# Convolution, gated feed-forward and differential-attention trunk with split-precision matmuls

A Trainium2 kernel in Tile, and a series of changes to it. Each change is traced through the code, then its result is given.

The kernel runs a convolution block, two gated feed-forward blocks, two gated projection blocks and one differential attention block over 512 tokens of 1024 features, held as eight tiles `h[c]`. Most matmul operands are split into a rounded part `hi` and a remainder `lo`, and `mm3` adds three products into one PSUM accumulator. In the convolution the 31 taps of each chunk are shared out: TensorE applies the first ones with diagonal matrices into an `sc` tile, ScalarE and GpSimd add a second range into `pacc`, and VectorE adds the rest onto the `sc` tile. Tiles share a fixed number of slots per tag, and a slot passes on only when every recorded access to its tile is done. Semaphores are generated from the recorded reads and writes of each tile.

## The inputs

The reference program's inputs, by name, type and shape:

~~~text
x: float32 [1, 512, 1024]
p: float32 [2, 1, 512, 256]
conv_norm_g: float32 [1, 1024]
conv_w_pw1: float32 [1, 1024, 2048]
conv_b_pw1: float32 [1, 2048]
conv_dw_w: float32 [1, 31, 1024]
conv_dw_b: float32 [1, 1024]
conv_ln_g: float32 [1, 1024]
conv_ln_b: float32 [1, 1024]
conv_w_pw2: float32 [1, 1024, 1024]
conv_b_pw2: float32 [1, 1024]
attn_norm_g: float32 [1, 1024]
attn_w_qkv: float32 [1, 1024, 3072]
attn_q_norm_g: float32 [1, 64]
attn_k_norm_g: float32 [1, 64]
attn_lambda_q1: float32 [1, 64]
attn_lambda_k1: float32 [1, 64]
attn_lambda_q2: float32 [1, 64]
attn_lambda_k2: float32 [1, 64]
attn_sub_norm_g: float32 [1, 128]
attn_w_o: float32 [1, 1024, 1024]
rel_bias: float32 [32, 8]
ffn_norm_g: float32 [2, 1024]
ffn_w_gate: float32 [2, 1024, 2816]
ffn_w_up: float32 [2, 1024, 2816]
ffn_w_down: float32 [2, 2816, 1024]
ple_norm_g: float32 [2, 1024]
ple_w_gate: float32 [2, 1024, 1024]
ple_w_proj: float32 [2, 256, 1024]
~~~

## The kernel

This version passes the check below.

~~~python
import math
from contextlib import ExitStack
import numpy as np
import concourse.bass as bass
import concourse.tile as tile
from concourse import mybir
from concourse._compat import with_exitstack
from concourse.masks import make_identity
F32 = mybir.dt.float32
F32R = mybir.dt.float32r
AF = mybir.ActivationFunctionType
ALU = mybir.AluOpType
AX = mybir.AxisListType
PSUM = bass.MemoryType.PSUM
DRAM = bass.MemoryType.DRAM
P = 128
S = 512
D = 1024
NC = D // P
NH = 8
DH = 64
KW = 31
DFF = 2816
FC = DFF // P
PARTS = [(0, 8), (8, 8), (16, 6)]
EPS = 1e-6
LAMBDA_INIT = 0.8 - 0.6 * math.exp(-0.3 * 1)
NEG = -1.0e30
RW = 640
VEC = {}
_at = 0
for _n, _c in (
    ("conv_g", 8), ("b_pw1", 16), ("dw_b", 8), ("ln_g", 8), ("ln_b", 8), ("b_pw2", 8),
    ("attn_g", 8), ("ffn_g0", 8), ("ffn_g1", 8), ("ple_g0", 8), ("ple_g1", 8),
    ("sub_g", 1), ("q_g", 1), ("k_g", 1), ("dw_w", 8 * KW),
):
    VEC[_n] = (_at, _c)
    _at += _c
NV = _at
N_PW1, N_PROJ, N_PW2, N_PLE, N_V, N_QK, N_WO = 16, 2, 8, 8, 8, 16, 8
N_FFN = sum(2 * n + NC for _, n in PARTS)
PE_TAPS = (4, 4, 4, 5, 5, 5, 8, 10)
POOL_TAPS = (11, 11, 11, 11, 11, 11, 10, 9)
@with_exitstack
def trunk(ctx, tc, xT, pT, wts, vec, rel, onehot, lamv, out):
    nc = tc.nc
    V, A, G, T = nc.vector, nc.scalar, nc.gpsimd, nc.tensor
    pool = ctx.enter_context(tc.tile_pool(name="sb", bufs=1))
    psum = ctx.enter_context(tc.tile_pool(name="ps", bufs=1, space=PSUM))
    dram = ctx.enter_context(tc.tile_pool(name="dr", bufs=1, space=DRAM))
    uid = [0]
    def sb(shape, tag, bufs, dt=F32):
        uid[0] += 1
        return pool.tile(shape, dt, tag=tag, name=f"{tag}_{uid[0]}", bufs=bufs)
    def ps(tag, bufs, shape=(P, S)):
        uid[0] += 1
        return psum.tile(list(shape), F32, tag=tag, name=f"{tag}_{uid[0]}", bufs=bufs)
    mm = lambda: ps("mm", 4)
    sc = lambda: ps("sc", 2)
    tp = lambda: ps("tp", 2)
    wk = lambda dt=F32, shape=(P, S): sb(list(shape), "wk", 4, dt)
    big = lambda dt=F32, shape=(P, S): sb(list(shape), "big", 5, dt)
    f = lambda ap: ap.bitcast(F32)
    vt = sb([P, NV], "vec", 1)
    nc.scalar.dma_start(vt, vec)
    def col(name, i=0):
        a, _ = VEC[name]
        return vt[:, a + i : a + i + 1]
    ident = sb([P, P], "ident", 1)
    make_identity(nc, ident)
    ones = sb([P, P], "ones", 1)
    V.memset(ones, 1.0)
    ones2 = sb([P, 2], "ones2", 1, F32R)
    V.tensor_copy(ones2, ones[:, 0:2])
    mhalf = sb([P, 8], "mhalf", 1)
    V.memset(mhalf, -0.5)
    wnext = [0]
    def weight(n=1024):
        i = wnext[0]
        wnext[0] += 1
        raw = sb([P, 1024], "wraw", 2)
        nc.sync.dma_start(raw[:, :n], wts[i, :, :n])
        hi = sb([P, 1024], "whi", 4, F32R)
        lo = sb([P, 1024], "wlo", 4, F32R)
        A.copy(hi[:, :n], raw[:, :n])
        V.tensor_tensor(lo[:, :n], raw[:, :n], f(hi[:, :n]), ALU.subtract)
        return hi, lo
    def mm3(acc, a, b, first, last):
        (ah, al), (bh, bl) = a, b
        T.matmul(acc, al, bh, start=first, stop=False)
        T.matmul(acc, ah, bl, start=False, stop=False)
        T.matmul(acc, ah, bh, start=False, stop=last)
    def wpart(w, k):
        return tuple(t[:, k * P : (k + 1) * P] for t in w)
    def both(t):
        return t[0], t[1]
    h = [sb([P, S], f"h{c}", 1) for c in range(NC)]
    def split_scaled(src, scale, hi, lo):
        A.activation(hi, src, AF.Copy, scale=scale)
        V.scalar_tensor_tensor(lo, src, scale, f(hi), ALU.mult, ALU.subtract)
    class Norm:
        def __init__(self, g, acc_engine=None):
            self.g, self.u, self.acc = g, [], sb([P, S], "acc", 1)
            self.eng = acc_engine or G
        def chunk(self, c):
            hi = sb([P, S], f"A{2 * c}", 1, F32R)
            lo = sb([P, S], f"A{2 * c + 1}", 1, F32R)
            split_scaled(h[c], col(self.g, c), hi, lo)
            self.u.append((hi, lo))
            if c == 0:
                A.activation(self.acc, h[c], AF.Square)
            else:
                sq = wk()
                A.activation(sq, h[c], AF.Square)
                self.eng.tensor_tensor(self.acc, self.acc, sq, ALU.add)
        def columns(self):
            sh, sl = wk(F32R), wk(F32R)
            A.copy(sh, self.acc)
            V.tensor_tensor(sl, self.acc, f(sh), ALU.subtract)
            t = tp()
            for b in range(4):
                o = t[:, 2 * b : 2 * b + 2]
                T.matmul(o, sh[:, b * P : (b + 1) * P], ones2, start=True, stop=False)
                T.matmul(o, sl[:, b * P : (b + 1) * P], ones2, start=False, stop=True)
            return rsqrt_cols(t[:, 0:8:2], 4, 1.0 / D)
        def rows(self):
            r = sb([P, S], "rb", 1)
            A.copy(r, to_rows(self.columns()))
            return r
    def rsqrt_cols(src, n, inv):
        v = sb([P, 8], "v8", 2)
        V.tensor_scalar(v[:, :n], src, inv, EPS, ALU.mult, ALU.add)
        r = sb([P, 8], "r8", 2)
        G.tensor_tensor(r[:, :n], v[:, :n], mhalf[:, :n], ALU.pow)
        return r[:, :n]
    def to_rows(r):
        dg = wk()
        V.tensor_tensor(
            dg.rearrange("p (b t) -> p b t", b=4),
            ident.unsqueeze(1).to_broadcast([P, 4, P]),
            r.unsqueeze(2).to_broadcast([P, 4, P]),
            ALU.mult,
        )
        t = tp()
        T.matmul(t, ones, dg, start=True, stop=True)
        return t
    norm = Norm("conv_g", V)
    pairs = []
    for c in range(NC):
        nc.scalar.dma_start(h[c], xT[c])
        if c == 0:
            pairs.append((weight(), weight()))
    for c in range(NC):
        norm.chunk(c)
    NPE = max(PE_TAPS)
    dwh = sb([P, NC, NPE], "dwh", 1, F32R)
    dwl = sb([P, NC, NPE], "dwl", 1, F32R)
    dww = vt[:, VEC["dw_w"][0] : VEC["dw_w"][0] + NC * KW].rearrange("p (c j) -> p c j", c=NC)[:, :, 0:NPE]
    A.copy(dwh, dww)
    V.tensor_tensor(dwl, dww, f(dwh), ALU.subtract)
    def pfeatures(layer):
        raw = sb([P, 1024], "C0", 2)
        nc.scalar.dma_start(raw, pT[layer])
        hi, lo = sb([P, 1024], "C1", 2, F32R), sb([P, 1024], "C2", 2, F32R)
        A.copy(hi, raw)
        V.tensor_tensor(lo, raw, f(hi), ALU.subtract)
        return hi, lo
    def project(ph, m, w, o):
        acc = mm()
        for k in range(2):
            mm3(
                acc,
                wpart(w, 2 * (m % 4) + k),
                tuple(t[:, k * S : (k + 1) * S] for t in ph),
                k == 0,
                k == 1,
            )
        A.copy(o, acc)
        return o
    y = []
    PAD = KW - 1
    ups = {}
    accs = {}
    rb = None
    tmean = None
    def half(w):
        acc = mm()
        for k in range(NC):
            mm3(acc, wpart(w, k), norm.u[k], k == 0, k == NC - 1)
        return acc
    def wt(c, j):
        return col("dw_w", c * KW + j)
    def pe_taps(c):
        up = ups[c]
        acc = accs[c] = sc()
        uh = sb([P, S + PAD], "wth", 2, F32R)
        ul = sb([P, S + PAD], "wtl", 2, F32R)
        A.copy(uh, up)
        V.tensor_tensor(ul, up, f(uh), ALU.subtract)
        for j in range(PE_TAPS[c]):
            dg = sb([P, 4, P], "bias", 2, F32R)
            dh, dl = dg[:, 0], dg[:, 1]
            A.activation(dh, ident, AF.Copy, scale=f(dwh[:, c, j : j + 1]))
            A.activation(dl, ident, AF.Copy, scale=f(dwl[:, c, j : j + 1]))
            mm3(
                acc, (dh, dl), (uh[:, j : j + S], ul[:, j : j + S]),
                j == 0, j == PE_TAPS[c] - 1,
            )
    def other_taps(c):
        up, acc = ups[c], accs[c]
        tap = lambda j: up[:, j : j + S]
        a, b = PE_TAPS[c], PE_TAPS[c] + POOL_TAPS[c]
        pacc = wk()
        for j in range(a, b):
            if j == a:
                A.activation(pacc, tap(j), AF.Identity, scale=wt(c, j), bias=col("dw_b", c))
            else:
                pr = big()
                A.activation(pr, tap(j), AF.Copy, scale=wt(c, j))
                G.tensor_tensor(pacc, pacc, pr, ALU.add)
        for j in range(b, KW):
            V.scalar_tensor_tensor(acc, tap(j), wt(c, j), acc, ALU.mult, ALU.add)
        yc = sb([P, S], f"B{c}", 1)
        V.tensor_tensor(yc, acc, pacc, ALU.add)
        y.append(yc)
    def mean(c):
        T.matmul(tmean, ones, y[c], start=(c == 0), stop=(c == NC - 1))
    for c in range(NC):
        wa, wg = pairs[c]
        if c + 1 < NC:
            pairs.append((weight(), weight()))
        pg = half(wg)
        if c > 0:
            pe_taps(c - 1)
        pa = half(wa)
        if c == 0:
            rb = norm.rows()
            tmean = tp()
        tg, ta = big(), big()
        V.tensor_tensor(tg, pg, rb, ALU.mult)
        A.activation(tg, tg, AF.Sigmoid, bias=col("b_pw1", 8 + c))
        V.tensor_tensor(ta, pa, rb, ALU.mult)
        up = ups[c] = sb([P, S + PAD], f"C{c % 4}", 2)
        G.memset(up[:, :PAD], 0.0)
        V.scalar_tensor_tensor(up[:, PAD:], ta, col("b_pw1", c), tg, ALU.add, ALU.mult)
        if c > 0:
            other_taps(c - 1)
        if c > 1:
            mean(c - 2)
    pe_taps(NC - 1)
    mean(NC - 2)
    other_taps(NC - 1)
    mean(NC - 1)
    tvar = sc()
    for c in range(NC):
        V.scalar_tensor_tensor(y[c], tmean, -1.0 / D, y[c], ALU.mult, ALU.add)
        sq = wk()
        A.activation(sq, y[c], AF.Square)
        T.matmul(tvar, ones, sq, start=(c == 0), stop=(c == NC - 1))
    vs = sb([P, 8], "v8", 2)
    junk = wk()
    for b in range(4):
        V.tensor_tensor_reduce(
            out=junk[:, b * P : (b + 1) * P], in0=tvar[:, b * P : (b + 1) * P], in1=ident,
            scale=1.0, scalar=0.0, op0=ALU.mult, op1=ALU.add, accum_out=vs[:, b : b + 1],
        )
    lrow = to_rows(rsqrt_cols(vs[:, 0:4], 4, 1.0 / D))
    pp = []
    scr1 = dram.tile([NC, P, S], F32, tag="pp1", name="pp1")
    for layer in range(2):
        ph = pfeatures(layer)
        for m in range(NC):
            if m % 4 == 0:
                w = weight()
            if layer == 0:
                pp.append(project(ph, m, w, sb([P, S], f"D{m}", 1)))
            else:
                nc.scalar.dma_start(scr1[m], project(ph, m, w, big()))
    z = []
    for c in range(NC):
        V.tensor_tensor(y[c], y[c], lrow, ALU.mult)
        A.activation(y[c], y[c], AF.Silu, scale=col("ln_g", c), bias=col("ln_b", c))
        hi = sb([P, S], f"A{2 * c}", 1, F32R)
        lo = sb([P, S], f"A{2 * c + 1}", 1, F32R)
        A.copy(hi, y[c])
        V.tensor_tensor(lo, y[c], f(hi), ALU.subtract)
        z.append((hi, lo))
    def linear(n_in, src, consume, group0=1):
        m = 0
        while m < NC:
            g = group0 if m == 0 else 1
            ws = [weight(n_in * P) for _ in range(g)]
            accs = [mm() for _ in range(g)]
            for k in range(n_in):
                for w_, a_ in zip(ws, accs):
                    mm3(a_, wpart(w_, k), src[k], k == 0, k == n_in - 1)
            for i in range(g):
                consume(m + i, accs[i])
            m += g
    norm = Norm("ffn_g0")
    def add_conv(m, acc):
        V.scalar_tensor_tensor(h[m], acc, col("b_pw2", m), h[m], ALU.add, ALU.add)
        norm.chunk(m)
    linear(NC, z, add_conv, 3)
    def ffn(norm, after):
        rb = None
        for at, (f0, n) in enumerate(PARTS):
            hid = []
            for i in range(n):
                wg, wu = weight(), weight()
                pg, pu = mm(), mm()
                for k in range(NC):
                    mm3(pg, wpart(wg, k), norm.u[k], k == 0, k == NC - 1)
                for k in range(NC):
                    mm3(pu, wpart(wu, k), norm.u[k], k == 0, k == NC - 1)
                if rb is None:
                    rb = norm.rows()
                tg, tu = big(), big()
                V.tensor_tensor(tg, pg, rb, ALU.mult)
                A.activation(tg, tg, AF.Silu)
                V.tensor_tensor(tu, pu, rb, ALU.mult)
                V.tensor_tensor(tu, tu, tg, ALU.mult)
                hl = sb([P, 2, S], f"B{i}", 1, F32R)
                A.copy(hl[:, 0], tu)
                V.tensor_tensor(hl[:, 1], tu, f(hl[:, 0]), ALU.subtract)
                hid.append((hl[:, 0], hl[:, 1]))
            def add(m, acc):
                V.tensor_tensor(h[m], acc, h[m], ALU.add)
                if at == len(PARTS) - 1:
                    after.chunk(m)
            linear(n, hid, add, 2)
    def ple(norm, pp, after):
        rb = []
        def gate(m, acc):
            if not rb:
                rb.append(norm.rows())
            t = big()
            V.tensor_tensor(t, acc, rb[0], ALU.mult)
            A.activation(t, t, AF.Sigmoid)
            V.tensor_tensor(t, t, pp[m], ALU.mult)
            V.tensor_tensor(h[m], h[m], t, ALU.add)
            after(m)
        linear(NC, norm.u, gate)
    n2 = Norm("ple_g0")
    ffn(norm, n2)
    norm = Norm("attn_g")
    ple(n2, pp, norm.chunk)
    rl = sb([33, NH], "rl", 1)
    V.memset(rl, 1.0)
    nc.scalar.dma_start(rl[0:32, :], rel)
    oh = sb([33, RW], "C0", 2)
    nc.scalar.dma_start(oh, onehot)
    brow = sb([NH, RW], "C1", 2)
    for k in range(2):
        t = tp()
        T.matmul(t[0:NH, 0 : RW // 2], rl, oh[:, k * (RW // 2) : (k + 1) * (RW // 2)], start=True, stop=True)
        V.tensor_copy(brow[:, k * (RW // 2) : (k + 1) * (RW // 2)], t[0:NH, 0 : RW // 2])
    scr = dram.tile([NH, RW], F32, tag="scr", name="scr")
    nc.scalar.dma_start(scr, brow)
    def bias(hd):
        b = sb([P, S], "bias", 2)
        nc.scalar.dma_start(b, bass.AP(scr.tensor, scr.offset + hd * RW, [[1, P], [1, S]]))
        return b
    lv = wk(F32, (P, 4, DH))
    nc.scalar.dma_start(lv, bass.AP(lamv.tensor, lamv.offset, [[0, P], [DH, 4], [1, DH]]))
    V.tensor_tensor(lv[:, 0:2], lv[:, 0:2], lv[:, 2:4], ALU.mult)
    lam = sb([P, 4], "lam", 1)
    V.tensor_reduce(out=lam[:, 0:2], in_=lv[:, 0:2], op=ALU.add, axis=AX.X)
    A.activation(lam[:, 0:2], lam[:, 0:2], AF.Exp)
    V.tensor_tensor(lam[:, 2:3], lam[:, 1:2], lam[:, 0:1], ALU.subtract)
    V.tensor_scalar(lam[:, 3:4], lam[:, 2:3], -LAMBDA_INIT, None, ALU.add)
    mlam = lam[:, 3:4]
    gains = sb([P, 2], "gains", 1)
    V.tensor_scalar(gains[:, 0:1], col("q_g"), float(DH) ** -0.5, None, ALU.mult)
    V.tensor_scalar(gains[:, 1:2], col("sub_g"), 1.0 - LAMBDA_INIT, None, ALU.mult)
    u = norm.u
    rcol = [None]
    def slab():
        ws = [weight() for _ in range(4)]
        return [
            tuple(t[:, j * S : (j + 1) * S] for t in ws[k])
            for k in range(4)
            for j in range(2)
        ]
    def tokens(ws, tb):
        acc = mm()
        for k in range(NC):
            a = tuple(t[:, tb * P : (tb + 1) * P] for t in u[k])
            mm3(acc, a, ws[k], k == 0, k == NC - 1)
        if rcol[0] is None:
            r = sb([P, 4], "rcol", 1)
            V.tensor_copy(r, norm.columns())
            rcol[0] = r
        return acc, rcol[0][:, tb : tb + 1]
    val = {}
    for s in range(2):
        ws = slab()
        for tb in range(4):
            acc, r = tokens(ws, tb)
            vt_ = sb([P, 4, 2, P], f"B{4 * s + tb}", 1, F32R)
            a3 = acc.rearrange("p (h d) -> p h d", h=4)
            A.activation(vt_[:, :, 0, :], a3, AF.Copy, scale=r)
            V.scalar_tensor_tensor(vt_[:, :, 1, :], a3, r, f(vt_[:, :, 0, :]), ALU.mult, ALU.subtract)
            for i in range(4):
                val[4 * s + i, tb] = vt_[:, i].rearrange("p a d -> p (a d)")
    qk = {}
    def unit(pair, ws, tb):
        if tb == 0:
            qk[pair] = [sb([P, 2, S], f"C{i}", 2, F32R) for i in range(4)]
        acc, r = tokens(ws, tb)
        q = big()
        A.activation(q, acc, AF.Copy, scale=r)
        sq = wk()
        G.tensor_tensor(sq, q, q, ALU.mult)
        ss = sb([P, 8], "v8", 2)
        V.tensor_reduce(out=ss, in_=sq.rearrange("p (g d) -> p g d", g=8), op=ALU.add, axis=AX.X)
        rs = rsqrt_cols(ss, 8, 1.0 / DH)
        q3 = q.rearrange("p (g d) -> p g d", g=8)
        G.tensor_tensor(q3, q3, rs.unsqueeze(2).to_broadcast([P, 8, DH]), ALU.mult)
        return pair, tb, q
    def unit_end(pair, tb, q):
        qh, ql, kh, kl = qk[pair]
        t = tp()
        for i in range(4):
            T.transpose(t[:, i * P : (i + 1) * P], q[:, i * P : (i + 1) * P], ident)
        t4 = t.rearrange("p (h c t) -> p h c t", h=2, c=2)
        for c, g, hi, lo in ((0, gains[:, 0:1], qh, ql), (1, col("k_g"), kh, kl)):
            cut = slice(tb * P, (tb + 1) * P)
            A.activation(hi[:, :, cut], t4[:, :, c], AF.Copy, scale=g)
            V.scalar_tensor_tensor(lo[:, :, cut], t4[:, :, c], g, f(hi[:, :, cut]), ALU.mult, ALU.subtract)
    biases = {}
    state = {}
    def stage_s(hd, qb):
        if qb == 0:
            biases[hd] = bias(hd)
        b = biases[hd]
        n = (qb + 1) * P
        brev = bass.AP(b.tensor, b.offset + (S - 1) - (S - n), [list(b.ap[0]), [-1, n]])
        qh, ql, kh, kl = qk[hd // 2]
        i = hd % 2
        es, st = [], sb([P, 8], "st", 4)
        for c in range(2):
            rows = slice(c * DH, (c + 1) * DH)
            cut = slice(qb * P, (qb + 1) * P)
            acc = sc()
            mm3(
                acc[:, :n],
                (qh[rows, i, cut], ql[rows, i, cut]),
                (kh[rows, i, 0:n], kl[rows, i, 0:n]),
                True, True,
            )
            e = big()
            V.tensor_tensor_reduce(
                out=e[:, :n], in0=acc[:, :n], in1=brev, scale=-1.0, scalar=3.0e38,
                op0=ALU.add, op1=ALU.min, accum_out=st[:, c : c + 1],
            )
            A.activation(e[:, :n], e[:, :n], AF.Exp, scale=-1.0, bias=st[:, c : c + 1], accum_out=st[:, 2 + c : 3 + c])
            es.append(e)
        V.reciprocal(st[:, 4:6], st[:, 2:4])
        V.tensor_tensor(st[:, 6:7], st[:, 5:6], mlam, ALU.mult)
        V.tensor_scalar(es[1][:, :n], es[1][:, :n], st[:, 6:7], None, ALU.mult)
        V.scalar_tensor_tensor(es[0][:, :n], es[0][:, :n], st[:, 4:5], es[1][:, :n], ALU.mult, ALU.add)
        state[hd, qb] = es[0]
    def stage_t(hd, qb):
        w_ = state[hd, qb]
        n = (qb + 1) * P
        t = tp()
        for k in range(qb + 1):
            T.transpose(t[:, k * P : (k + 1) * P], w_[:, k * P : (k + 1) * P], ident)
        hi, lo = sb([P, S], "wth", 2, F32R), sb([P, S], "wtl", 2, F32R)
        A.copy(hi[:, :n], t[:, :n])
        V.tensor_tensor(lo[:, :n], t[:, :n], f(hi[:, :n]), ALU.subtract)
        state[hd, qb] = hi, lo
    oacc = {}
    osb = {}
    def stage_a(hd, qb):
        if qb % 2 == 0:
            oacc[hd, qb // 2] = mm()
        o = oacc[hd, qb // 2][:, (qb % 2) * 2 * P : (qb % 2 + 1) * 2 * P]
        hi, lo = state[hd, qb]
        for k in range(qb + 1):
            cut = slice(k * P, (k + 1) * P)
            T.matmul(o, hi[:, cut], val[hd, k], start=(k == 0), stop=False)
            T.matmul(o[:, 0:P], lo[:, cut], val[hd, k][:, 0:P], start=False, stop=(k == qb))
        if qb % 2 == 1:
            if qb == 1:
                osb[hd] = sb([P, S], f"D{hd}", 1)
            half = osb[hd][:, (qb // 2) * 2 * P : (qb // 2 + 1) * 2 * P].rearrange("p (a d) -> p a d", a=2)
            t4 = oacc[hd, qb // 2].rearrange("p (a c d) -> p a c d", a=2, c=2)
            A.copy(half, t4[:, :, 1])
            V.tensor_tensor(half, t4[:, :, 0], half, ALU.add)
        if qb == 3:
            o_ = osb[hd]
            sq = wk()
            A.activation(sq, o_, AF.Square)
            ss = sb([P, 8], "v8", 2)
            V.tensor_reduce(out=ss[:, 0:4], in_=sq.rearrange("p (g d) -> p g d", g=4), op=ALU.add, axis=AX.X)
            rs = rsqrt_cols(ss[:, 0:4], 4, 1.0 / P)
            o3 = o_.rearrange("p (g d) -> p g d", g=4)
            G.tensor_tensor(o3, o3, rs.unsqueeze(2).to_broadcast([P, 4, P]), ALU.mult)
    ot = {}
    def stage_o(hd):
        t = tp()
        for i in range(4):
            T.transpose(t[:, i * P : (i + 1) * P], osb[hd][:, i * P : (i + 1) * P], ident)
        hi = sb([P, S], f"A{2 * hd}", 1, F32R)
        lo = sb([P, S], f"A{2 * hd + 1}", 1, F32R)
        split_scaled(t, gains[:, 1:2], hi, lo)
        ot[hd] = (hi, lo)
    def attention(heads):
        todo = [(hd, qb) for hd in heads for qb in range(4)]
        for n in range(len(todo) + 3):
            if n < len(todo):
                stage_s(*todo[n])
            if 0 <= n - 2 < len(todo):
                stage_t(*todo[n - 2])
            if 0 <= n - 3 < len(todo):
                stage_a(*todo[n - 3])
            yield
    def drive(gen, n):
        for _ in range(n):
            next(gen, None)
    steps = attention(range(NH))
    waiting = None
    for pair in range(4):
        ws = slab()
        for tb in range(4):
            now = unit(pair, ws, tb)
            if waiting:
                unit_end(*waiting)
            waiting = now
            if pair > 0:
                drive(steps, 2)
    unit_end(*waiting)
    for hd in range(5):
        stage_o(hd)
    for hd in range(5, NH):
        drive(steps, 4 if hd < NH - 1 else 99)
        stage_o(hd)
    for m in range(NC):
        pp[m] = sb([P, S], f"D{m}", 1)
        nc.scalar.dma_start(pp[m], scr1[m])
    norm = Norm("ffn_g1")
    def add_attn(m, acc):
        V.tensor_tensor(h[m], acc, h[m], ALU.add)
        norm.chunk(m)
    linear(NC, [ot[hd] for hd in range(NH)], add_attn, 4)
    n2 = Norm("ple_g1")
    ffn(norm, n2)
    def store(m):
        nc.sync.dma_start(out[m], h[m])
    ple(n2, pp, store)
def _stationary(w):
    k, n = w.shape
    return w.reshape(k // P, P, n // P, P).transpose(2, 1, 0, 3).reshape(n // P, P, k)
def _moving(w):
    return w.reshape(4, 2, P, S).transpose(0, 2, 1, 3).reshape(4, P, 2 * S)
def _onehot():
    i = np.arange(RW)
    n = i - (P - 1)
    m = np.maximum(n, 1).astype(np.float32)
    large = 16 + (np.log(m / np.float32(16)) / np.float32(math.log(8)) * np.float32(16)).astype(np.int32)
    b = np.where(n < 16, np.maximum(n, 0), np.minimum(large, 31))
    oh = np.zeros((33, RW), np.float32)
    keep = n >= 0
    oh[b[keep], i[keep]] = 1.0
    oh[32, ~keep] = NEG
    return oh
def _layout(a):
    def pad(t):
        return np.concatenate([t, np.zeros(t.shape[:2] + (1024 - t.shape[2],), t.dtype)], 2) if t.shape[2] < 1024 else t
    tiles = []
    pw1 = _stationary(a["conv_w_pw1"][0])
    for c in range(NC):
        tiles += [pw1[c], pw1[8 + c]]
    def proj(i):
        t = _stationary(a["ple_w_proj"][i])
        return [t[4 * j : 4 * j + 4].transpose(1, 0, 2).reshape(P, 1024) for j in range(2)]
    def ffn(i):
        g, u = _stationary(a["ffn_w_gate"][i]), _stationary(a["ffn_w_up"][i])
        r = []
        for f0, n in PARTS:
            for c in range(f0, f0 + n):
                r += [g[c], u[c]]
            r += list(pad(_stationary(a["ffn_w_down"][i][f0 * P : (f0 + n) * P])))
        return r
    tiles += proj(0) + proj(1)
    tiles += list(_stationary(a["conv_w_pw2"][0]))
    tiles += ffn(0)
    tiles += list(_stationary(a["ple_w_gate"][0]))
    qkv = a["attn_w_qkv"][0]
    for s in range(2):
        tiles += list(_moving(qkv[:, 2 * D + s * S : 2 * D + (s + 1) * S]))
    for pr in range(4):
        cols = []
        for hd in (2 * pr, 2 * pr + 1):
            cols += [qkv[:, hd * P : (hd + 1) * P], qkv[:, D + hd * P : D + (hd + 1) * P]]
        tiles += list(_moving(np.concatenate(cols, 1)))
    tiles += list(_stationary(a["attn_w_o"][0]))
    tiles += ffn(1)
    tiles += list(_stationary(a["ple_w_gate"][1]))
    def chunks(v):
        return v.reshape(-1, P).T
    vecs = {
        "conv_g": a["conv_norm_g"][0], "b_pw1": a["conv_b_pw1"][0], "dw_b": a["conv_dw_b"][0],
        "ln_g": a["conv_ln_g"][0], "ln_b": a["conv_ln_b"][0], "b_pw2": a["conv_b_pw2"][0],
        "attn_g": a["attn_norm_g"][0], "ffn_g0": a["ffn_norm_g"][0], "ffn_g1": a["ffn_norm_g"][1],
        "ple_g0": a["ple_norm_g"][0], "ple_g1": a["ple_norm_g"][1], "sub_g": a["attn_sub_norm_g"][0],
        "q_g": np.tile(a["attn_q_norm_g"][0], 2), "k_g": np.tile(a["attn_k_norm_g"][0], 2),
    }
    cols = [chunks(vecs[n]) for n in VEC if n != "dw_w"]
    cols.append(a["conv_dw_w"][0].T.reshape(NC, P, KW).transpose(1, 0, 2).reshape(P, NC * KW))
    return {
        "xT": a["x"][0].T.reshape(NC, P, S),
        "pT": a["p"][:, 0].transpose(0, 2, 1).reshape(2, 2, P, S).transpose(0, 2, 1, 3).reshape(2, P, 2 * S),
        "wts": np.stack(tiles),
        "vec": np.concatenate(cols, 1),
        "rel": a["rel_bias"],
        "onehot": _onehot(),
        "lamv": np.stack([a[f"attn_lambda_{n}"][0] for n in ("q1", "q2", "k1", "k2")]),
    }
def kernel(**inputs):
    import concourse.bacc as bacc
    from concourse.bass_utils import run_bass_kernel_spmd
    arrays = {k: np.ascontiguousarray(v) for k, v in _layout({k: np.asarray(v) for k, v in inputs.items()}).items()}
    nc = bacc.Bacc("TRN2", target_bir_lowering=False, num_devices=1)
    ins = {
        k: nc.dram_tensor(f"in_{k}", v.shape, mybir.dt.from_np(v.dtype), kind="ExternalInput").ap()
        for k, v in arrays.items()
    }
    out = nc.dram_tensor("out_t", (NC, P, S), F32, kind="ExternalOutput").ap()
    with tile.TileContext(nc) as tc:
        trunk(tc, *ins.values(), out)
    r = run_bass_kernel_spmd(nc, [{f"in_{k}": v for k, v in arrays.items()}], core_ids=[0])
    got = np.asarray(r.results[0]["out_t"])
    return np.ascontiguousarray(got.reshape(D, S).T)[None]
~~~

## The check

Each version is built for the chip and then run in the instruction-level simulator with its race detector on. The run must end, and the outputs must be finite and agree with the reference within bounds. A version can fail by a data race (a PSUM bank conflict among them), a semaphore race, a deadlock, NaN or inf, wrong values, a read of memory that it has not written, or a refusal by the build. The simulator fills memory that was never written with NaN and refuses most reads of bytes that still belong to an earlier tile. Tile gives a tile its slot at its first write; tiles of one tag take their slots in the order in which the code first writes them, while other ready work may be reordered; a deadlock over slots is found when the kernel is built.

## Change 1, to the kernel above

~~~diff
--- before.py
+++ after.py
@@ -39,8 +39,8 @@
 NV = _at
 N_PW1, N_PROJ, N_PW2, N_PLE, N_V, N_QK, N_WO = 16, 2, 8, 8, 8, 16, 8
 N_FFN = sum(2 * n + NC for _, n in PARTS)
-PE_TAPS = (4, 4, 4, 5, 5, 5, 8, 10)
-POOL_TAPS = (11, 11, 11, 11, 11, 11, 10, 9)
+PE_TAPS = (0, 5, 5, 6, 6, 6, 8, 14)
+POOL_TAPS = (12, 11, 11, 11, 11, 11, 10, 6)
 @with_exitstack
 def trunk(ctx, tc, xT, pT, wts, vec, rel, onehot, lamv, out):
     nc = tc.nc
@@ -62,7 +62,8 @@
     big = lambda dt=F32, shape=(P, S): sb(list(shape), "big", 5, dt)
     f = lambda ap: ap.bitcast(F32)
     vt = sb([P, NV], "vec", 1)
-    nc.scalar.dma_start(vt, vec)
+    NVA = VEC["dw_w"][0]
+    nc.scalar.dma_start(vt[:, :NVA], vec[:, :NVA])
     def col(name, i=0):
         a, _ = VEC[name]
         return vt[:, a + i : a + i + 1]
@@ -70,20 +71,20 @@
     make_identity(nc, ident)
     ones = sb([P, P], "ones", 1)
     V.memset(ones, 1.0)
-    ones2 = sb([P, 2], "ones2", 1, F32R)
-    V.tensor_copy(ones2, ones[:, 0:2])
     mhalf = sb([P, 8], "mhalf", 1)
     V.memset(mhalf, -0.5)
     wnext = [0]
-    def weight(n=1024):
+    def weight(n=1024, pieces=1):
         i = wnext[0]
         wnext[0] += 1
         raw = sb([P, 1024], "wraw", 2)
-        nc.sync.dma_start(raw[:, :n], wts[i, :, :n])
         hi = sb([P, 1024], "whi", 4, F32R)
         lo = sb([P, 1024], "wlo", 4, F32R)
-        A.copy(hi[:, :n], raw[:, :n])
-        V.tensor_tensor(lo[:, :n], raw[:, :n], f(hi[:, :n]), ALU.subtract)
+        for k in range(pieces):
+            cut = slice(k * n // pieces, (k + 1) * n // pieces)
+            nc.sync.dma_start(raw[:, cut], wts[i, :, cut])
+            A.copy(hi[:, cut], raw[:, cut])
+            V.tensor_tensor(lo[:, cut], raw[:, cut], f(hi[:, cut]), ALU.subtract)
         return hi, lo
     def mm3(acc, a, b, first, last):
         (ah, al), (bh, bl) = a, b
@@ -114,15 +115,10 @@
                 A.activation(sq, h[c], AF.Square)
                 self.eng.tensor_tensor(self.acc, self.acc, sq, ALU.add)
         def columns(self):
-            sh, sl = wk(F32R), wk(F32R)
-            A.copy(sh, self.acc)
-            V.tensor_tensor(sl, self.acc, f(sh), ALU.subtract)
             t = tp()
             for b in range(4):
-                o = t[:, 2 * b : 2 * b + 2]
-                T.matmul(o, sh[:, b * P : (b + 1) * P], ones2, start=True, stop=False)
-                T.matmul(o, sl[:, b * P : (b + 1) * P], ones2, start=False, stop=True)
-            return rsqrt_cols(t[:, 0:8:2], 4, 1.0 / D)
+                T.matmul(t[:, b : b + 1], self.acc[:, b * P : (b + 1) * P], ones[:, 0:1], start=True, stop=True)
+            return rsqrt_cols(t[:, 0:4], 4, 1.0 / D)
         def rows(self):
             r = sb([P, S], "rb", 1)
             A.copy(r, to_rows(self.columns()))
@@ -145,12 +141,13 @@
         T.matmul(t, ones, dg, start=True, stop=True)
         return t
     norm = Norm("conv_g", V)
-    pairs = []
     for c in range(NC):
         nc.scalar.dma_start(h[c], xT[c])
-        if c == 0:
-            pairs.append((weight(), weight()))
-    for c in range(NC):
+    nc.scalar.dma_start(vt[:, NVA:], vec[:, NVA:])
+    w0 = weight(pieces=2)
+    norm.chunk(0)
+    pairs = [(w0, weight(pieces=2))]
+    for c in range(1, NC):
         norm.chunk(c)
     NPE = max(PE_TAPS)
     dwh = sb([P, NC, NPE], "dwh", 1, F32R)
@@ -181,6 +178,7 @@
     PAD = KW - 1
     ups = {}
     accs = {}
+    dgs = [0]
     rb = None
     tmean = None
     def half(w):
@@ -193,6 +191,8 @@
     def pe_taps(c):
         up = ups[c]
         acc = accs[c] = sc()
+        if not PE_TAPS[c]:
+            return
         uh = sb([P, S + PAD], "wth", 2, F32R)
         ul = sb([P, S + PAD], "wtl", 2, F32R)
         A.copy(uh, up)
@@ -218,6 +218,9 @@
                 pr = big()
                 A.activation(pr, tap(j), AF.Copy, scale=wt(c, j))
                 G.tensor_tensor(pacc, pacc, pr, ALU.add)
+        if not a:
+            V.tensor_scalar(acc, tap(b), wt(c, b), None, ALU.mult)
+            b += 1
         for j in range(b, KW):
             V.scalar_tensor_tensor(acc, tap(j), wt(c, j), acc, ALU.mult, ALU.add)
         yc = sb([P, S], f"B{c}", 1)
@@ -227,15 +230,16 @@
         T.matmul(tmean, ones, y[c], start=(c == 0), stop=(c == NC - 1))
     for c in range(NC):
         wa, wg = pairs[c]
+        if c == 0:
+            pg, pa = half(wg), half(wa)
+            rb = norm.rows()
+            tmean = tp()
         if c + 1 < NC:
             pairs.append((weight(), weight()))
-        pg = half(wg)
         if c > 0:
+            pg = half(wg)
             pe_taps(c - 1)
-        pa = half(wa)
-        if c == 0:
-            rb = norm.rows()
-            tmean = tp()
+            pa = half(wa)
         tg, ta = big(), big()
         V.tensor_tensor(tg, pg, rb, ALU.mult)
         A.activation(tg, tg, AF.Sigmoid, bias=col("b_pw1", 8 + c))
~~~

The change rebalances the convolution taps, giving chunk 0 no TensorE taps, loads `vec` in two parts and the first weights in two pieces, sums `self.acc` by plain fp32 matmuls, and reorders the opening. Two things are to be checked: whether `other_taps` writes chunk 0's `acc` before accumulating into it, and whether the `dw_w` columns of `vt` are loaded before anything reads them.

`PE_TAPS[0]` is 0, so `pe_taps(0)` assigns `accs[0]` and returns without a matmul. In `other_taps(0)`, `a` is 0 and `b` is 12, and taps 0 to 11 go to `pacc`, which the `AF.Identity` activation starts. Because `a` is 0, `V.tensor_scalar(acc, tap(b), wt(c, b), None, ALU.mult)` writes all 512 columns from tap 12 and `b` becomes 13. The loop then adds taps 13 to 30 onto written data, and 12 + 1 + 18 makes 31.

The entries of `VEC` before `dw_w` hold 99 columns, so the two DMAs fill columns 0 to 98 and 99 to 346. The second stands ahead of `A.copy(dwh, dww)`, the `dwl` subtraction and every `wt`, and each of these reads waits for that write.

In `columns`, four complete matmuls write columns 0 to 3 of `t`. The Trainium skill, "PSUM — Partial Sum Buffer", says a starting matmul clears its bank's written bits but not the data, so `t[:, 0:4]` holds all four sums.

Verdict: it passes the check.

Result: the version passed the check.

## Change 2, on top of change 1

~~~diff
--- before.py
+++ after.py
@@ -74,7 +74,7 @@
     mhalf = sb([P, 8], "mhalf", 1)
     V.memset(mhalf, -0.5)
     wnext = [0]
-    def weight(n=1024, pieces=1):
+    def weight(n=1024, pieces=1, between=()):
         i = wnext[0]
         wnext[0] += 1
         raw = sb([P, 1024], "wraw", 2)
@@ -83,6 +83,8 @@
         for k in range(pieces):
             cut = slice(k * n // pieces, (k + 1) * n // pieces)
             nc.sync.dma_start(raw[:, cut], wts[i, :, cut])
+            if k < len(between):
+                between[k]()
             A.copy(hi[:, cut], raw[:, cut])
             V.tensor_tensor(lo[:, cut], raw[:, cut], f(hi[:, cut]), ALU.subtract)
         return hi, lo
@@ -141,12 +143,15 @@
         T.matmul(t, ones, dg, start=True, stop=True)
         return t
     norm = Norm("conv_g", V)
-    for c in range(NC):
-        nc.scalar.dma_start(h[c], xT[c])
-    nc.scalar.dma_start(vt[:, NVA:], vec[:, NVA:])
-    w0 = weight(pieces=2)
+    def load(c):
+        return lambda: nc.sync.dma_start(h[c], xT[c])
+    w0 = weight(pieces=2, between=(load(0),))
     norm.chunk(0)
-    pairs = [(w0, weight(pieces=2))]
+    w1 = weight(pieces=2, between=(load(1), load(2)))
+    pairs = [(w1, w0)]
+    for c in range(3, NC):
+        load(c)()
+    nc.sync.dma_start(vt[:, NVA:], vec[:, NVA:])
     for c in range(1, NC):
         norm.chunk(c)
     NPE = max(PE_TAPS)
@@ -191,8 +196,6 @@
     def pe_taps(c):
         up = ups[c]
         acc = accs[c] = sc()
-        if not PE_TAPS[c]:
-            return
         uh = sb([P, S + PAD], "wth", 2, F32R)
         ul = sb([P, S + PAD], "wtl", 2, F32R)
         A.copy(uh, up)
@@ -235,7 +238,7 @@
             rb = norm.rows()
             tmean = tp()
         if c + 1 < NC:
-            pairs.append((weight(), weight()))
+            pairs.append((weight(), weight())[::-1])
         if c > 0:
             pg = half(wg)
             pe_taps(c - 1)
@@ -576,7 +579,7 @@
     tiles = []
     pw1 = _stationary(a["conv_w_pw1"][0])
     for c in range(NC):
-        tiles += [pw1[c], pw1[8 + c]]
+        tiles += [pw1[8 + c], pw1[c]]
     def proj(i):
         t = _stationary(a["ple_w_proj"][i])
         return [t[4 * j : 4 * j + 4].transpose(1, 0, 2).reshape(P, 1024) for j in range(2)]
~~~

The change moves the `h` and second `vec` loads to the sync queue, the first three among the weight pieces, puts each gate weight before its value weight, and drops the early return from `pe_taps`. Two things are to be checked: whether the order of `tiles` in `_layout` matches the order in which `pairs` is unpacked, and whether chunk 0's `uh` and `ul`, which no matmul reads, give up their `wth` and `wtl` slots.

`_layout` lists `pw1[8 + c]` and then `pw1[c]`, and `weight` consumes tiles in call order. So `w0` is `pw1[8]`, the gate, and `w1` is `pw1[0]`, the value. `pairs = [(w1, w0)]` unpacks into `wa, wg` with the value first. For later chunks `(weight(), weight())[::-1]` fetches the gate first and then reverses the tuple. `pg` therefore meets its own bias, `col("b_pw1", 8 + c)`.

`pe_taps(0)` reads `up`, whose 30 columns of padding and 512 of data are both written in the preceding trip. `uh` has one writer and one reader, the `ul` subtraction; `ul` has only its writer, since `range(0)` runs no `mm3`. A slot is released when all recorded accesses are done, so both come free for chunk 2.

`load(0)` precedes `norm.chunk(0)`, and the other seven loads precede the loop over chunks 1 to 7. The second `vec` load precedes `A.copy(dwh, dww)`. Chunk 0's `acc` is first written by `V.tensor_scalar`.

Verdict: it passes the check.

Result: the version passed the check.

## Change 3, on top of change 1

~~~diff
--- before.py
+++ after.py
@@ -78,13 +78,11 @@
         i = wnext[0]
         wnext[0] += 1
         raw = sb([P, 1024], "wraw", 2)
+        nc.sync.dma_start(raw[:, :n], wts[i, :, :n])
         hi = sb([P, 1024], "whi", 4, F32R)
         lo = sb([P, 1024], "wlo", 4, F32R)
-        for k in range(pieces):
-            cut = slice(k * n // pieces, (k + 1) * n // pieces)
-            nc.sync.dma_start(raw[:, cut], wts[i, :, cut])
-            A.copy(hi[:, cut], raw[:, cut])
-            V.tensor_tensor(lo[:, cut], raw[:, cut], f(hi[:, cut]), ALU.subtract)
+        A.copy(hi[:, :n], raw[:, :n])
+        V.tensor_tensor(lo[:, :n], raw[:, :n], f(hi[:, :n]), ALU.subtract)
         return hi, lo
     def mm3(acc, a, b, first, last):
         (ah, al), (bh, bl) = a, b
@@ -198,8 +196,10 @@
         A.copy(uh, up)
         V.tensor_tensor(ul, up, f(uh), ALU.subtract)
         for j in range(PE_TAPS[c]):
-            dg = sb([P, 4, P], "bias", 2, F32R)
-            dh, dl = dg[:, 0], dg[:, 1]
+            if j % 2 == 0:
+                dg = sb([P, 4, P], f"D{dgs[0] % 8}", 1, F32R)
+                dgs[0] += 1
+            dh, dl = dg[:, j % 2 * 2], dg[:, j % 2 * 2 + 1]
             A.activation(dh, ident, AF.Copy, scale=f(dwh[:, c, j : j + 1]))
             A.activation(dl, ident, AF.Copy, scale=f(dwl[:, c, j : j + 1]))
             mm3(
~~~

The change loads and splits every weight tile whole again, and places the diagonal matrices of two taps per tile in the `D0` to `D7` tags instead of one tap's in `bias`. Two things are to be checked: whether each `D` slot is released by its matmuls before its next tile is written, and whether each tap's `dh` and `dl` occupy their own quarters of `dg`.

Chunks 1 to 7 have 5, 5, 6, 6, 6, 8 and 14 TensorE taps, so they take 3, 3, 3, 3, 3, 4 and 7 tiles: 26 tiles dealt in turn to eight tags of one slot. A tag returns after eight tiles, and no chunk uses more than seven, so the previous owner always belongs to an earlier chunk. The new tile's first write, `A.activation(dh, ident, AF.Copy, ...)`, waits until the owner's activations and matmuls are done. Those matmuls need only the earlier chunk's `uh`, `ul`, `acc` and diagonals, so the wait ends.

`dg` is `[P, 4, P]`. An even `j` uses quarters 0 and 1, an odd `j` quarters 2 and 3, and every chunk opens a new tile at `j` = 0. With five taps the third tile leaves quarters 2 and 3 unwritten, and no `mm3` names them.

`weight` copies and subtracts the same `:n` columns that its DMA wrote. The argument `pieces` is accepted and unused, so the calls with `pieces=2` load whole tiles.

Verdict: it passes the check.

Result: the version passed the check.

## Change 4, to the kernel above

~~~diff
--- before.py
+++ after.py
@@ -62,7 +62,8 @@
     big = lambda dt=F32, shape=(P, S): sb(list(shape), "big", 5, dt)
     f = lambda ap: ap.bitcast(F32)
     vt = sb([P, NV], "vec", 1)
-    nc.scalar.dma_start(vt, vec)
+    NVA = VEC["dw_w"][0]
+    nc.scalar.dma_start(vt[:, :NVA], vec[:, :NVA])
     def col(name, i=0):
         a, _ = VEC[name]
         return vt[:, a + i : a + i + 1]
@@ -193,6 +194,8 @@
     def pe_taps(c):
         up = ups[c]
         acc = accs[c] = sc()
+        if not PE_TAPS[c]:
+            return
         uh = sb([P, S + PAD], "wth", 2, F32R)
         ul = sb([P, S + PAD], "wtl", 2, F32R)
         A.copy(uh, up)
~~~

The change loads only the first `NVA` columns of `vec` into `vt` with the opening DMA, and adds an early return to `pe_taps` for chunks whose `PE_TAPS` entry is zero. Two things are to be checked: whether every column of `vt` that `dww` and `wt` read has been written, and whether `acc` is started by a matmul for every chunk under the current `PE_TAPS`.

`VEC` counts 99 columns ahead of `dw_w` and 8 × 31 = 248 in it, so `vt` has 347 columns. `NVA` is `VEC["dw_w"][0]`, which is 99. The DMA `nc.scalar.dma_start(vt[:, :NVA], vec[:, :NVA])` writes columns 0 to 98, and no other line of the kernel writes `vt`. Columns 99 to 346 stay unwritten.

`dww` views `vt` from column 99, ten columns for each of eight chunks, and `A.copy(dwh, dww)` reads that view. The one DMA into `vt` never touched those bytes, so the copy reads memory without contents. The `dwl` subtraction needs `dwh` and follows it, while `wt(c, j)` is first used in `other_taps(0)`, after `pe_taps(0)` has used `dwh`. On a chip the taps would be whatever SBUF held.

The early return changes nothing: the smallest entry of `PE_TAPS` is 4, so every chunk reaches `mm3` with `first` true at `j == 0` and `acc` is started. The run breaks on `vt`.

Verdict: it reads memory that it has not written, or goes out of bounds.

Result: the version read memory that it had not written, or went out of bounds.

~~~text
RuntimeError: Attempt to read data for sbuf tensor vec_1_63 (id: 6) accessed memory that's uninitialized
~~~

## Change 5, on top of change 1

~~~diff
--- before.py
+++ after.py
@@ -191,15 +191,15 @@
     def pe_taps(c):
         up = ups[c]
         acc = accs[c] = sc()
-        if not PE_TAPS[c]:
-            return
         uh = sb([P, S + PAD], "wth", 2, F32R)
         ul = sb([P, S + PAD], "wtl", 2, F32R)
         A.copy(uh, up)
         V.tensor_tensor(ul, up, f(uh), ALU.subtract)
         for j in range(PE_TAPS[c]):
-            dg = sb([P, 4, P], "bias", 2, F32R)
-            dh, dl = dg[:, 0], dg[:, 1]
+            if j % 2 == 0:
+                dg = sb([P, 4, P], f"D{dgs[0] % 8}", 1, F32R)
+                dgs[0] += 1
+            dh, dl = dg[:, j % 2 * 2], dg[:, j % 2 * 2 + 1]
             A.activation(dh, ident, AF.Copy, scale=f(dwh[:, c, j : j + 1]))
             A.activation(dl, ident, AF.Copy, scale=f(dwl[:, c, j : j + 1]))
             mm3(
~~~

The change removes the early return from `pe_taps`, so chunk 0 also splits `up`, and stores the diagonals of two taps per tile in the rotating `D` tags. Two things are to be checked: whether the `wth` and `wtl` slots that chunk 0 writes without a matmul that reads them become free for later chunks, and whether each `D` slot is released before its next tile's first write.

In `pe_taps(0)`, `A.copy(uh, up)` writes `uh` and `V.tensor_tensor(ul, up, f(uh), ALU.subtract)` reads it and writes `ul`. `up` is complete by then, 30 padding columns from the memset and 512 from the gate product. `range(PE_TAPS[0])` is empty, so no `mm3` follows. A slot is given back when every recorded access of its tile is done: two for `uh`, one for `ul`. With two slots per tag, chunk 1 takes the second and chunk 2 gets the first after that subtraction.

`dgs[0]` counts 3, 3, 3, 3, 3, 4 and 7 tiles for chunks 1 to 7, and each tag comes round after eight. The next tile's first `A.activation(dh, ...)` waits for the `mm3` matmuls of the tile eight earlier. That tile is in an earlier chunk, since no chunk has more than seven, so its matmuls need nothing from the waiting chunk.

Chunk 0's `acc` gets no matmul; `V.tensor_scalar` writes it from tap 12 before taps 13 to 30 accumulate.

Verdict: it passes the check.

Result: the version passed the check.

## Change 6, on top of change 2

~~~diff
--- before.py
+++ after.py
@@ -196,13 +196,17 @@
     def pe_taps(c):
         up = ups[c]
         acc = accs[c] = sc()
+        if not PE_TAPS[c]:
+            return
         uh = sb([P, S + PAD], "wth", 2, F32R)
         ul = sb([P, S + PAD], "wtl", 2, F32R)
         A.copy(uh, up)
         V.tensor_tensor(ul, up, f(uh), ALU.subtract)
         for j in range(PE_TAPS[c]):
-            dg = sb([P, 4, P], "bias", 2, F32R)
-            dh, dl = dg[:, 0], dg[:, 1]
+            if j % 2 == 0:
+                dg = sb([P, 4, P], f"D{dgs[0] % 8}", 1, F32R)
+                dgs[0] += 1
+            dh, dl = dg[:, j % 2 * 2], dg[:, j % 2 * 2 + 1]
             A.activation(dh, ident, AF.Copy, scale=f(dwh[:, c, j : j + 1]))
             A.activation(dl, ident, AF.Copy, scale=f(dwl[:, c, j : j + 1]))
             mm3(
@@ -221,9 +225,6 @@
                 pr = big()
                 A.activation(pr, tap(j), AF.Copy, scale=wt(c, j))
                 G.tensor_tensor(pacc, pacc, pr, ALU.add)
-        if not a:
-            V.tensor_scalar(acc, tap(b), wt(c, b), None, ALU.mult)
-            b += 1
         for j in range(b, KW):
             V.scalar_tensor_tensor(acc, tap(j), wt(c, j), acc, ALU.mult, ALU.add)
         yc = sb([P, S], f"B{c}", 1)
~~~

The change adds an early return to `pe_taps` for chunks without TensorE taps, packs two taps' diagonals per tile in the `D` tags, and removes the `V.tensor_scalar` branch from `other_taps`. Two things are to be checked: whether each `D` slot is released before its next tile is written, and whether chunk 0's `acc` holds written data when `V.scalar_tensor_tensor` first reads it.

Chunks 1 to 7 fill 3, 3, 3, 3, 3, 4 and 7 `dg` tiles, dealt over eight tags of one slot. A tile's first `A.activation(dh, ...)` waits for the matmuls of the tile eight before it, which lies in an earlier chunk because no chunk has more than seven. Those matmuls need nothing from the waiting chunk, so the `D` slots are released in time.

`PE_TAPS[0]` is 0, so `pe_taps(0)` names `accs[0] = sc()` and returns without a matmul. In `other_taps(0)`, `a` is 0 and `b` is 12; taps 0 to 11 go to `pacc`. The next instruction is `V.scalar_tensor_tensor(acc, tap(j), wt(c, j), acc, ALU.mult, ALU.add)` with `j` = 12. It is the first to touch this tile, and `acc` is one of its inputs. The tile is the first of tag `sc`, so nothing has written its slot.

VectorE therefore reads 512 unwritten columns of PSUM. On a chip chunk 0's sum would start from whatever the bank held.

Verdict: it reads memory that it has not written, or goes out of bounds.

Result: the version read memory that it had not written, or went out of bounds.

~~~text
RuntimeError: Attempt to read data for psum tensor sc_70_291 (id: 7) accessed memory that's uninitialized
~~~
